# A change to a kernel

A Trainium2 kernel in raw Bass for eight cores. Each change is traced through the code before it is run; then its result is given, and at the end why.

## The inputs

From the reference program:

~~~python
D_MODEL = 2048
BATCH = 1
SEQ = 256
DEPTH = 1
GRID_W = 64
NA_HEADS = 16
NA_HEAD_DIM = 64
NA_WIDTH = NA_HEADS * NA_HEAD_DIM
NA_WIN_R = 8
NA_WIN_C = 16
GLA_HEADS = 4
GLA_DK = D_MODEL // (2 * GLA_HEADS)
GLA_DV = D_MODEL // GLA_HEADS
GLA_K = GLA_HEADS * GLA_DK
GLA_V = GLA_HEADS * GLA_DV
GLA_GATE_RANK = 16
GLA_TAU = 16.0
GLA_CHUNK = 64
PEER_HEADS = 8
PEER_NKEYS = 128
PEER_N = PEER_NKEYS * PEER_NKEYS
PEER_DKEY = 256
PEER_TOPK = 16
PEER_BLOCK = 128
PLE_DIM = 256
LN_EPS = 1e-5
DEEPNORM_ALPHA = (2.0 * DEPTH) ** 0.25
DEEPNORM_BETA = (8.0 * DEPTH) ** -0.25
IN_SPLITS = (NA_WIDTH, NA_WIDTH, NA_WIDTH, GLA_K, GLA_K, GLA_V, GLA_V, GLA_GATE_RANK, GLA_GATE_RANK, D_MODEL, D_MODEL)
IN_WIDTH = sum(IN_SPLITS)
IN_SPLIT_POINTS = tuple(int(c) for c in np.cumsum(IN_SPLITS)[:-1])
kernel_name = 'hybrid_natten_gla_peer_encoder'
_drawn_inputs = setup_inputs
def setup_inputs(seed: int = 0) -> dict:
    key = jax.random.key(seed)
    ks = jax.random.split(key, 25)
    def nrm(k, shape, scale):
        return jax.random.normal(k, shape, jnp.float32) * scale
    L, D = DEPTH, D_MODEL
    return {
        'x': nrm(ks[0], (BATCH, SEQ, D), 1.0),
        'p': nrm(ks[1], (L, BATCH, SEQ, PLE_DIM), 1.0),
        'ln_emb_g': 1.0 + nrm(ks[2], (D,), 0.02),
        'ln_emb_b': nrm(ks[3], (D,), 0.02),
        'w_in': nrm(ks[4], (L, D, IN_WIDTH), D ** -0.5),
        'b_in': nrm(ks[5], (L, IN_WIDTH), 0.01),
        'na_rpb': nrm(ks[6], (L, NA_HEADS, 2 * NA_WIN_R - 1, 2 * NA_WIN_C - 1), 0.1),
        'gla_gk_up_f': nrm(ks[7], (L, GLA_GATE_RANK, GLA_K), GLA_GATE_RANK ** -0.5),
        'gla_gk_bias_f': nrm(ks[8], (L, GLA_K), 0.01),
        'gla_gk_up_b': nrm(ks[9], (L, GLA_GATE_RANK, GLA_K), GLA_GATE_RANK ** -0.5),
        'gla_gk_bias_b': nrm(ks[10], (L, GLA_K), 0.01),
        'gla_norm_g': 1.0 + nrm(ks[11], (L, GLA_DV), 0.02),
        'w_proj_a': nrm(ks[12], (L, NA_WIDTH, D), NA_WIDTH ** -0.5),
        'w_proj_b': nrm(ks[13], (L, GLA_V, D), GLA_V ** -0.5),
        'w_out': nrm(ks[14], (L, D, D), DEEPNORM_BETA * D ** -0.5),
        'ln_a_g': 1.0 + nrm(ks[15], (L, D), 0.02),
        'ln_a_b': nrm(ks[16], (L, D), 0.02),
        'peer_wq': nrm(ks[17], (L, D, PEER_HEADS * PEER_DKEY), D ** -0.5),
        'peer_sub_keys': nrm(ks[18], (L, PEER_HEADS, 2, PEER_NKEYS, PEER_DKEY // 2), (PEER_DKEY // 2) ** -0.5),
        'peer_u': nrm(ks[19], (L, PEER_N, D), D ** -0.5),
        'peer_v': nrm(ks[20], (L, PEER_N, D), DEEPNORM_BETA),
        'w_ple': nrm(ks[21], (L, PLE_DIM, D), DEEPNORM_BETA * PLE_DIM ** -0.5),
        'w_ple_gate': nrm(ks[22], (L, D, D), D ** -0.5),
        'ln_b_g': 1.0 + nrm(ks[23], (L, D), 0.02),
        'ln_b_b': nrm(ks[24], (L, D), 0.02),
    }
def setup_inputs(seed=0):
    import zlib
    import numpy as np
    out = dict(_drawn_inputs(seed))
    spreads = {}
    factors = {'b_in': 2.969,
     'na_rpb': 2.956,
     'gla_gk_bias_f': 8.0,
     'gla_gk_bias_b': 8.0,
     'gla_norm_g': 3.68,
     'ln_b_g': 2.88,
     'ln_b_b': 2.837}
    for name, (base, spread) in spreads.items():
        noise = np.random.default_rng([zlib.crc32(name.encode()), seed]).standard_normal(out[name].shape)
        drawn = base * np.exp(spread * noise) if base else spread * noise
        out[name] = jnp.asarray(drawn.astype(out[name].dtype))
    for name, factor in factors.items():
        out[name] = (out[name] * factor).astype(out[name].dtype)
    return out
~~~

## The kernel

This version passes the check below. Parts that the changes do not touch are left out, as marked.

~~~python
from contextlib import ExitStack
import concourse.bass as bass
from concourse import mybir
CORES = 8
P = 128
D = 2048
T = 256
OWN = T // CORES
KC = D // P
FOLD = P // OWN
FW = D // FOLD
BLOCKS = T // P
NA_HEADS, NA_DIM, GRID_W, WIN_R, WIN_C = 16, 64, 64, 8, 16
NA_W = NA_HEADS * NA_DIM
GLA_HEADS, DK, DV, RANK, TAU = 4, 256, 512, 16, 16.0
GLA_K = GLA_HEADS * DK
KB = GLA_K // P
PEER_HEADS, NKEYS, TOPK = 8, 128, 16
HP = 2 * PEER_HEADS
SLOTS = PEER_HEADS * TOPK * OWN // P
PLE = 256
EPS = 1e-5
ALPHA = 2.0 ** 0.25
LOWEST = -3.0e38
MASKED = -1.0e30
DECAY_W = T + OWN
NEAR = T // GRID_W * (OWN + WIN_C // 2)
FAR = NEAR - P
C_NQ, C_NK, C_NV = 0, NA_W, 2 * NA_W
C_GQ, C_GK = 3 * NA_W, 3 * NA_W + GLA_K
C_GV = C_GK + GLA_K
C_GG = C_GV + D
C_LR = C_GG + D
C_GA = C_LR + 2 * RANK
C_GB = C_GA + D
RING = 9
TILE = D
HEAVY = {"gk": T, "nk": NEAR, "nv": NEAR}
SHARE = {"gk": 9, "nk": 5, "nv": 5}
SPREAD = ("gq", "nq", "gg", "ga", "gb", "gv", "pb")
LATE = ("pa", "wo", "wq", "pg", "ple")
TILES_OF = {"gq": 8, "nq": 8, "gk": 8, "nk": 8, "nv": 8, "gg": KC, "ga": KC, "gb": KC, "gv": KC, "pa": NA_W // P,
            "pb": KC, "wo": KC, "wq": KC, "pg": KC, "ple": PLE // P}
LEAD, TRAIL = 10, 10
IN_COLS = {"gq": C_GQ, "nq": C_NQ, "gk": C_GK, "nk": C_NK, "nv": C_NV, "gg": C_GG, "ga": C_GA, "gb": C_GB, "gv": C_GV}
IN_AT = {m: sum(TILES_OF[n] for n in list(IN_COLS)[:i]) for i, m in enumerate(IN_COLS)}
def _stream():
    lights = [(m, k) for m in SPREAD for k in range(TILES_OF[m])]
    heavies = [(m, k) for m in HEAVY for k in range(TILES_OF[m])]
    order, done, share = [], 0, 0
    for m, k in heavies:
        upto = LEAD + share * (len(lights) - TRAIL - LEAD) // sum(SHARE[n] for n, _ in heavies)
        order += lights[done:upto] + [(m, k)]
        done, share = upto, share + SHARE[m]
    order += lights[done:] + [(m, k) for m in LATE for k in range(TILES_OF[m])]
    for at, tile in ((2, ("rank", 0)), (4, ("up", 0)), (8, ("up", 1))):
        order.insert(at, tile)
    return order
STREAM = _stream()
AT = {tile: n for n, tile in enumerate(STREAM)}
DONE = {m: AT[m, n - 1] + 1 for m, n in TILES_OF.items()}
GATHERS = len(STREAM)
LIGHT = SPREAD + LATE + ("y",)
LIGHT_AT = {m: n for n, m in enumerate(LIGHT)}
LIGHT_BANK = {m: 4 + n % 2 for n, m in enumerate(LIGHT)}
SHORT = ([f"decay{n}" for n in range(2 * KB)] +
         ["gq_t", "nq_t", "att", "emb_stat", "emb_gain", "emb_shift", "row_sums"] +
         [f"att_h{n}" for n in range(KC // 4)] +
         ["norm", "na_s0", "na_s1", "na_p0", "na_p1", "o_t", "na_out", "m_t", "a_sum", "a_var", "h2_t"] +
         [f"rows{n}" for n in range(FOLD)] +
         ["pq_t", "key_scores", "b_sum", "b_var"])
SHORT_AT = {name: n for n, name in enumerate(SHORT)}
FOLDED = ["emb_g", "emb_b", "a_g", "a_b", "b_g", "b_b", "norm", "gg", "ga", "gb", "gv", "q"]
K_IDENT = 0
K_GROUP = K_IDENT + P
K_SAME = K_GROUP + P
K_TOKEN = K_SAME + P
K_MASK = K_TOKEN + OWN
K_IOTA = K_MASK + 2 * BLOCKS * OWN
K_SUMS = K_IOTA + TOPK
K_COLS = K_SUMS + BLOCKS * 2 * DECAY_W
V_GAIN, V_SHIFT = 0, KC
V_GK = 2 * KC
V_NK = V_GK + KB
V_NV = V_NK + KB
V_RANK = V_NV + KB
V_COLS = V_RANK + 1
class Line:
    def __init__(self, eng, sem, nop=False):
        self.eng, self.sem, self.n, self.nop = eng, sem, 0, nop
    def step(self, ins):
        self.n += 1
        ins.then_inc(self.sem, 1)
        self.eng.wait_ge(self.sem, self.n)
        if self.nop:
            self.eng.nop(nofuse=True)
def encoder_layer(nc, x_in, x_fold, consts, vectors, folded, na_bias, w_in, w_rank, decay_up,
                  w_proj_a, w_proj_b, w_out, p_t, w_ple, peer_wq, keys, w_ple_gate, peer_u, peer_v, out):
    F32, U32 = mybir.dt.float32, mybir.dt.uint32
    ALU, ACT, AX = mybir.AluOpType, mybir.ActivationFunctionType, mybir.AxisListType
    with ExitStack() as ctx:
        def sb(name, cols, dt=F32):
            return ctx.enter_context(nc.sbuf_tensor(name, [P, cols], dt))
        def sem(name):
            return ctx.enter_context(nc.semaphore(name))
        ring = sb("weight_ring", RING * TILE)
        const = sb("constants", K_COLS)
        vec = sb("vector_table", V_COLS)
        fold = sb("folded_tables", 3 * FW)
        xn = sb("x_normed", BLOCKS * D)
        h_t = sb("h_features", KC * T)
        logs = sb("decay_logs", 2 * BLOCKS * GLA_K)
        decay = sb("decays", 2 * KB * DECAY_W)
        k_t = sb("keys_by_feature", KB * T)
        bias = sb("na_bias_table", 4 * NEAR)
        gq = sb("gla_q", DK)
        nq = sb("na_q", 256)
# ... lines 118 to 122 left out
        y_t = sb("na_out_t", KB * OWN)
# ... lines 124 to 145 left out
        small = sb("small", 32)
        hidden = sb("hidden", 3 * SLOTS)
        gate = sb("expert_gate", SLOTS)
        experts = sb("expert_index", SLOTS, U32)
        top_i = sb("top_index", 4 * TOPK, U32)
        pair_p = sb("pair_pos", 2 * TOPK, U32)
        ranks = sb("pair_ranks", 4 * TOPK, U32)
        logs_abs = decay[:, 0:2 * BLOCKS * GLA_K]
        att_h = decay[:, 0:KC * P]
        na_v = logs[:, 0:2 * NA_W]
        na_s = logs[:, 2 * NA_W:2 * NA_W + 4 * NEAR]
        na_pt = logs[:, 3 * NA_W:3 * NA_W + 8 * P]
        na_vt = k_t[:, 0:KB * NEAR]
        key_t = xn[:, 0:HP * NKEYS]
        rows = xn[:, D:2 * D]
        scores = h_t[:, 0:4 * NKEYS]
        score_rest = h_t[:, 512:1024]
        pairs = h_t[:, 1024:1536]
        pair_rest = h_t[:, 1536:2048]
        match = h_t[:, 2048:2560]
        top_v = h_t[:, 2560:2624]
        top_f = h_t[:, 2624:2688]
        pair_v = h_t[:, 2688:2720]
        ranks_f = h_t[:, 2720:2784]
        row_col = h_t[:, 2784:2848]
        gate_sum = h_t[:, 2848:2852]
        ps = ctx.enter_context(nc.psum_tensor("psum", [P, 8 * FW], F32))
        def bank(n, a=0, b=FW, p0=0, p1=P):
            return ps[p0:p1, n * FW + a:n * FW + b]
        ident = const[:, K_IDENT:K_IDENT + P]
        same = const[:, K_SAME:K_SAME + P]
# ... lines 177 to 179 left out
        def mask(d):
            a = K_MASK + d * BLOCKS * OWN
            m = const[:, a:a + BLOCKS * OWN].rearrange("p (j i) -> p j i", j=BLOCKS)
            return m.unsqueeze(2).to_broadcast([P, BLOCKS, GLA_HEADS, OWN])
        def decay_sums(tb, d):
            a = K_SUMS + (tb * 2 + d) * DECAY_W
            return const[:, a:a + DECAY_W]
        def folded_table(name, a=0, b=FW):
            n = FOLDED.index(name)
            return 32 * (n % 4), n // 4 * FW + a, n // 4 * FW + b
        def column(at):
            return vec[:, at:at + 1]
        def slot(pos, a=0, b=TILE, p0=0, p1=P):
            s = pos % RING * TILE
            return ring[p0:p1, s + a:s + b]
# ... lines 195 to 199 left out
        tile_used, hidden_done, rows_used = sem("tile_used"), sem("hidden_done"), sem("rows_used")
        consts_set = sem("consts_set")
        dve_line, act_line, top_line = sem("dve_line"), sem("act_line"), sem("top_line")
        emb_var, emb_std, emb_shift, own_stat_ready = (sem(n) for n in ("emb_var", "emb_std", "emb_shift", "own_stat_ready"))
        normed = [sem("normed_0"), sem("normed_1")]
        turned, feat_act, feat_dve = sem("x_turned"), sem("features_act"), sem("features_dve")
        rank_taken, z_min, z_abs = (sem(n) for n in ("rank_taken", "z_min", "z_abs"))
        log_done, logs_ready, decayed = sem("log_done"), sem("logs_ready"), sem("decayed")
        short_done = sem("short_done")
        short_taken = [sem("short_taken_6"), sem("short_taken_7")]
        light_taken = [sem("light_taken_4"), sem("light_taken_5")]
        heavy_act, heavy_dve = sem("all_tokens_taken_act"), sem("all_tokens_taken_dve")
        att_ready, sums_ready, shift_ready = sem("att_ready"), sem("row_sums_ready"), sem("att_shift_ready")
        gg_sig, a_sig, b_sig, rms_done = (sem(n) for n in ("gla_gate_sig", "sig_a_ready", "sig_b_ready", "rms_done"))
        na_max, na_exp, na_probs, na_v_turned, na_v_act, na_v_dve = (sem(n) for n in (
            "na_max", "na_exp", "na_probs", "na_v_turned", "na_v_act", "na_v_dve"))
        gains_done = sem("gains_done")
        merged, ln_square, h2_ready, out_ready = (sem(n) for n in (
            "merged", "ln_square", "h2_ready", "out_ready"))
        ple_sig, rest_ready, gates_shifted, gates_exp = (sem(n) for n in (
            "ple_sig", "residual2_ready", "gates_shifted", "gates_exp"))
        experts_ready, gelu_done, weights_ready = sem("experts_ready"), sem("gelu_done"), sem("expert_weights_ready")
        out_stored = sem("out_stored")
        def short_bank(name):
            return 6 + SHORT_AT[name] % 2
        def wait_short(eng, name):
            eng.wait_ge(short_done, SHORT_AT[name] + 1)
        def wait_short_taken(eng, name):
            n = SHORT_AT[name]
            eng.wait_ge(short_taken[n % 2], n // 2 + 1)
        def wait_light_taken(eng, m):
            n = LIGHT_AT[m]
            eng.wait_ge(light_taken[n % 2], n // 2 + 1)
        emitted = []
        def short_free(pe, name):
            n = SHORT_AT[name]
            emitted.append(name)
            assert len(emitted) == n + 1
            if n >= 2:
                pe.wait_ge(short_taken[n % 2], n // 2)
        block = ctx.enter_context(nc.Block())
        @block.sync
        def _(sp):
            def source(m, k):
                whole = {"pa": w_proj_a, "pb": w_proj_b, "wo": w_out, "wq": peer_wq, "pg": w_ple_gate, "ple": w_ple}
                if m in whole:
                    return slot(AT[m, k]), whole[m][k * P:(k + 1) * P, :]
                if m in IN_AT:
                    return slot(AT[m, k]), w_in[IN_AT[m] + k]
                if m == "rank":
                    return slot(AT[m, k], 0, KC * 64), w_rank
                return slot(AT[m, k], 0, GLA_K, 32 * k, 32 * (k + 1)), decay_up[k]
            sp.dma_start(const[:, 0:K_SAME], consts[:, 0:K_SAME]).then_inc(ident_landed, 16)
            sp.dma_start(vec[:], vectors).then_inc(ident_landed, 16)
            for tt in range(BLOCKS):
                for half in range(2):
# ... lines 256 to 258 left out
            for r in range(4):
                sp.dma_start(fold[32 * r:32 * r + FOLD, :], folded[r]).then_inc(fold_landed, 16)
            for pos, (m, k) in enumerate(STREAM):
                if (m, k) == ("up", 0):
                    sp.dma_start(const[:, K_SAME:K_COLS], consts[:, K_SAME:K_COLS]).then_inc(tables_landed, 16)
                if pos >= RING:
                    sp.wait_ge(tile_used, pos - RING + 1)
                dst, src = source(m, k)
                sp.dma_start(dst, src).then_inc(landed[pos % RING], 16)
            sp.wait_ge(out_ready, 1)
            sp.dma_start(out, tmp[:]).then_inc(out_stored, 16)
            sp.wait_ge(out_stored, 16)
        @block.gpsimd
        def _(pool):
            pool.wait_ge(tile_used, AT["gk", 0])
            pool.dma_start(h_own[:], x_fold).then_inc(own_landed, 16)
            pool.dma_start(bias[:], na_bias).then_inc(own_landed, 16)
# ... lines 276 to 279 left out
            for n in range(2 * SLOTS):
                if n < RING:
                    pool.wait_ge(tile_used, GATHERS + n - RING + 1)
                elif n < SLOTS + RING:
                    pool.wait_ge(hidden_done, n - RING + 1)
# ... lines 285 to 292 left out
        def _(pe):
            def mm(dst, lhs, rhs, start, stop):
                return pe.matmul(dst, lhs, rhs, start=start, stop=stop, skip_group_check=True)
            def spread(dst, name, a=0, b=FW, stop=True):
                p, a, b = folded_table(name, a, b)
                return mm(dst, group[p:p + FOLD, :], fold[p:p + FOLD, a:b], True, stop)
            def arrive(pos):
                pe.wait_ge(landed[pos % RING], 16 * (pos // RING + 1))
            pe.wait_ge(ident_landed, 32)
            for tt in range(BLOCKS):
# ... lines 303 to 312 left out
            def low_rank():
                arrive(AT["rank", 0])
                for k in range(KC):
                    ins = mm(bank(0, 0, T, 0, 64), slot(AT["rank", 0], k * 64, (k + 1) * 64), h_t[:, k * T:(k + 1) * T],
                             k == 0, k == KC - 1)
                ins.then_inc(tile_used, 1)
            def expand(d):
                if d == 0:
                    pe.wait_ge(rank_taken, 1)
                else:
                    pe.wait_ge(z_abs, 1)
                arrive(AT["up", d])
                r = slice(32 * d, 32 * d + RANK + 1)
                for tb in range(BLOCKS):
                    for n in range(2):
                        ins = mm(bank(2 * tb + n), rank_t[r, tb * P:(tb + 1) * P],
                                 slot(AT["up", d], n * FW, (n + 1) * FW, r.start, r.stop), True, True)
                ins.then_inc(tile_used, 1)
            def own_columns(c):
                return lambda k: h_t[:, k * T:k * T + OWN]
            def blocks_of(t):
                return lambda c: lambda k: t[:, k % 4 * P + k // 4 * OWN:k % 4 * P + (k // 4 + 1) * OWN]
            def light(m, k, lhs, table):
# ... lines 336 to 349 left out
                for j in range(per):
                    for c in range(FOLD):
                        a = j * (D // 2) + c * width
                        ins = mm(bank(b, 0, width, OWN * c, OWN * (c + 1)), lhs(c)(per * k + j), slot(pos, a, a + width),
                                 table is None and k == 0, last and j == per - 1)
                ins.then_inc(tile_used, 1)
            def heavy(m, k):
                pos, tokens = AT[m, k], HEAVY[m]
                if k == 0:
                    n = list(HEAVY).index(m)
                    if n > 0:
                        pe.wait_ge(heavy_act, n)
                        pe.wait_ge(heavy_dve, n)
                    else:
                        pe.wait_ge(z_abs, 2)
                arrive(pos)
                for j in range(2):
                    kk, last = 2 * k + j, k == 7 and j == 1
                    for fb in range(KB):
                        a, o = j * (D // 2) + fb * P, fb % 2 * T
                        ins = mm(bank(fb // 2, o, o + tokens), slot(pos, a, a + P), h_t[:, kk * T:kk * T + tokens],
                                 kk == 0 and fb % 2 == 0, last)
                ins.then_inc(tile_used, 1)
            def turn(name, src, blocks, dst=None):
                b = short_bank(name)
                short_free(pe, name)
                for n in range(blocks):
                    ins = pe.transpose(bank(b, n * P, (n + 1) * P), src[:, n * P:(n + 1) * P], ident)
                ins.then_inc(short_done, 1)
            def decay_exponents(n):
                d, fb = n // KB, n % KB
                name = f"decay{n}"
                pe.wait_ge(logs_ready, 2)
                pe.wait_ge(tables_landed, 16)
                short_free(pe, name)
                for tb in range(BLOCKS):
                    a = (d * BLOCKS + tb) * GLA_K + fb * P
                    ins = mm(bank(short_bank(name), 0, DECAY_W), logs[:, a:a + P], decay_sums(tb, d), tb == 0, tb == BLOCKS - 1)
                ins.then_inc(short_done, 1)
# ... lines 389 to 401 left out
            def att_row_sums():
                pe.wait_ge(att_ready, 1)
                short_free(pe, "row_sums")
                for jb in range(BLOCKS):
                    ins = mm(bank(short_bank("row_sums"), 0, P), ones[:], att[:, jb * P:(jb + 1) * P], jb == 0, jb == BLOCKS - 1)
                ins.then_inc(short_done, 1)
            def att_of_h(n):
                name = f"att_h{n}"
                short_free(pe, name)
                for q in range(4):
                    for jb in range(BLOCKS):
                        a = jb * D + (4 * n + q) * P
                        ins = mm(bank(short_bank(name), q * P, (q + 1) * P), xn[:, a:a + P], att[:, jb * P:(jb + 1) * P],
                                 jb == 0, jb == BLOCKS - 1)
                ins.then_inc(short_done, 1)
            def own_statistics():
                pe.wait_ge(own_stat_ready, 1)
                short_free(pe, "emb_stat")
                mm(bank(short_bank("emb_stat"), 0, 2), same[0:OWN, :], own_stat[0:OWN, :], True, True).then_inc(short_done, 1)
            def short_table(job, name):
                short_free(pe, job)
                spread(bank(short_bank(job)), name).then_inc(short_done, 1)
            def na_scores(e):
                name = f"na_s{e}"
                pe.wait_ge(heavy_act, 2)
                pe.wait_ge(heavy_dve, 2)
                wait_short_taken(pe, "nq_t")
                short_free(pe, name)
                r = slice(64 * e, 64 * e + 64)
                for b in range(2):
                    for c in range(FOLD):
                        ins = mm(bank(short_bank(name), b * NEAR, (b + 1) * NEAR, OWN * c, OWN * (c + 1)),
                                 nq_t[r, b * P + c * OWN:b * P + (c + 1) * OWN],
                                 k_t[r, (2 * c + b) * T:(2 * c + b) * T + NEAR], True, True)
                ins.then_inc(short_done, 1)
            def na_turn(jb):
                name, keys_n = f"na_p{jb}", P if jb == 0 else FAR
                pe.wait_ge(na_probs, 1)
                short_free(pe, name)
                for g in range(4):
                    a = g * NEAR + jb * P
                    ins = pe.transpose(bank(short_bank(name), g * P, (g + 1) * P, 0, keys_n), na_s[:, a:a + keys_n], ident)
                ins.then_inc(short_done, 1)
            def na_turn_values():
                pe.wait_ge(heavy_act, 3)
                pe.wait_ge(heavy_dve, 3)
                for fb in range(KB):
                    pe.transpose(bank(fb // 4, fb % 4 * P, (fb % 4 + 1) * P), na_vt[:, fb * NEAR:fb * NEAR + P], ident)
                for fb in range(KB):
                    ins = pe.transpose(bank(2 + fb // 4, fb % 4 * P, (fb % 4 + 1) * P, 0, FAR),
                                       na_vt[:, fb * NEAR + P:(fb + 1) * NEAR], ident)
                ins.then_inc(na_v_turned, 1)
            def na_values():
                wait_short_taken(pe, "na_p0")
                wait_short_taken(pe, "na_p1")
                pe.wait_ge(na_v_act, 1)
                pe.wait_ge(na_v_dve, 1)
                short_free(pe, "na_out")
                n = short_bank("na_out")
                for c in range(FOLD):
                    for b in range(2):
                        for e in range(2):
                            o, h, p = (2 * c + b) * OWN, 4 * c + 2 * b + e, (2 * e + b) * P + c * OWN
                            dst = bank(n, o, o + OWN, 64 * e, 64 * e + 64)
                            v = slice(h * NA_DIM, (h + 1) * NA_DIM)
                            mm(dst, na_v[:, v], na_pt[:, p:p + OWN], True, False)
                            ins = mm(dst, na_v[0:FAR, NA_W + v.start:NA_W + v.stop],
                                     na_pt[0:FAR, 4 * P + p:4 * P + p + OWN], False, True)
                ins.then_inc(short_done, 1)
            def final_gains():
                for n, name in enumerate(("a_g", "a_b", "b_g", "b_b")):
                    ins = spread(bank(n), name)
                ins.then_inc(gains_done, 1)
            def add_groups(name, col):
                short_free(pe, name)
                mm(bank(short_bank(name), 0, 1), same, small[:, col:col + 1], True, True).then_inc(short_done, 1)
            def norm_sums(x, m, n):
                wait_light_taken(pe, m)
                add_groups(f"{x}_sum", 0)
                pe.wait_ge(ln_square, n)
                add_groups(f"{x}_var", 2)
            def repeat_rows(c):
                name = f"rows{c}"
                short_free(pe, name)
                r = slice(OWN * c, OWN * (c + 1))
                mm(bank(short_bank(name)), same[r, :], h2[r, :], True, True).then_inc(short_done, 1)
            def key_scores():
                wait_short_taken(pe, "pq_t")
                pe.wait_ge(keys_landed, 16)
                short_free(pe, "key_scores")
                n = short_bank("key_scores")
                for q in range(4):
                    for c in range(FOLD):
                        ins = mm(bank(n, q * NKEYS, (q + 1) * NKEYS, OWN * c, OWN * (c + 1)),
                                 t_b[:, q * P + c * OWN:q * P + (c + 1) * OWN],
                                 key_t[:, (4 * c + q) * NKEYS:(4 * c + q + 1) * NKEYS], True, True)
                ins.then_inc(short_done, 1)
            def gq_turned():
                wait_light_taken(pe, "gq")
                turn("gq_t", gq, 2)
            def nq_turned():
                wait_light_taken(pe, "nq")
                turn("nq_t", nq, 2)
            def o_turned():
                wait_light_taken(pe, "gv")
                turn("o_t", tmp, 4)
            def pq_turned():
                wait_light_taken(pe, "wq")
                turn("pq_t", tmp, 4)
# ... lines 511 to 519 left out
            after[first + 2].append(lambda: short_table("emb_gain", "emb_g"))
            after[first + 3].append(lambda: short_table("emb_shift", "emb_b"))
            after[first + 5].append(att_row_sums)
            for n in range(KC // 4):
                after[first + 6 + n].append(lambda n=n: att_of_h(n))
            after[first + 10].append(lambda: short_table("norm", "norm"))
            first = AT["nk", 7] + 3
            for n in range(2):
                after[first + n].append(lambda n=n: na_scores(n))
                after[first + 6 + n].append(lambda n=n: na_turn(n))
            first = AT["nv", 7] + 2
            after[first].append(na_turn_values)
            after[first + 3].append(na_values)
            after[first + 4].append(final_gains)
            for c in range(FOLD):
                after[AT["wq", 2 + 2 * c]].append(lambda c=c: repeat_rows(c))
            after[AT["pg", 0]].append(pq_turned)
            after[AT["pg", 1]].append(key_scores)
            weight_of = {"gq": (own_columns, ("q", 0, 256)), "nq": (own_columns, ("q", 256, 512)),
                         "gg": (own_columns, ("gg",)), "ga": (own_columns, ("ga",)), "gb": (own_columns, ("gb",)),
                         "gv": (lambda c: lambda k: att_h[:, k * P + c * OWN:k * P + (c + 1) * OWN], ("gv",)),
                         "pa": (lambda c: lambda k: y_t[:, k * OWN:(k + 1) * OWN], None),
                         "pb": (blocks_of(t_a), None), "wo": (blocks_of(t_b), None),
                         "wq": (blocks_of(t_a), None), "pg": (blocks_of(t_a), None),
                         "ple": (lambda c: lambda k: p_own[:, k * OWN:(k + 1) * OWN], None)}
            for pos, (m, k) in enumerate(STREAM):
                if k == 0 and m not in HEAVY:
                    if m == "gv":
                        wait_short_taken(pe, "att_h2")
                        wait_short_taken(pe, "att_h3")
                    if m == "pa":
                        wait_short_taken(pe, "na_out")
                    if m == "pb":
                        o_turned()
                        wait_short_taken(pe, "o_t")
                    if m == "ple":
                        pe.wait_ge(own_landed, 16 * 3)
                    if m == "wo":
                        pe.wait_ge(merged, 1)
                        turn("m_t", cur, 4)
                        wait_short_taken(pe, "m_t")
                    if m == "wq":
                        norm_sums("a", "wo", 1)
                        pe.wait_ge(h2_ready, 1)
                        turn("h2_t", h2, 4)
                        wait_short_taken(pe, "h2_t")
                if m == "rank":
                    low_rank()
# ... lines 568 to 577 left out
            for g in range(SLOTS):
                if g % (SLOTS // 2) == 0:
                    pe.wait_ge(weights_ready, g // (SLOTS // 2) + 1)
                pos = GATHERS + SLOTS + g
                pe.wait_ge(gathered[pos % RING], 16 * ((SLOTS + g) // RING + 1))
                for c in range(FOLD):
                    ins = mm(bank(LIGHT_BANK["y"], 0, FW, OWN * c, OWN * (c + 1)), w_sel[:, g * OWN:(g + 1) * OWN],
# ... lines 585 to 588 left out
        def _(act):
            line = Line(act, act_line)
            def taken(name, ins):
                ins.then_inc(short_taken[SHORT_AT[name] % 2], 1)
            def copy_short(name, dst, a=0, b=FW):
                wait_short(act, name)
                taken(name, act.activation(dst, bank(short_bank(name), a, b), ACT.Copy))
# ... lines 596 to 605 left out
            for g in range(4):
# ... lines 607 to 610 left out
                ins.then_inc(feat_act, 1)
            act.wait_ge(tile_used, AT["rank", 0] + 1)
            act.activation(rank_t[0:64, :], bank(0, 0, T, 0, 64), ACT.Identity,
                           bias=vec[0:64, V_RANK:V_RANK + 1]).then_inc(rank_taken, 1)
            half = BLOCKS * GLA_K
            for d in range(2):
                act.wait_ge(z_min, d + 1)
                act.activation(logs_abs[:, d * half:(d + 1) * half], ps[:, 0:half], ACT.Abs).then_inc(z_abs, 1)
            act.wait_ge(z_abs, 2)
            for d in range(2):
# ... lines 621 to 623 left out
            for d in range(2):
                v = logs_abs[:, d * half:(d + 1) * half]
                act.activation(v, v, ACT.Ln, bias=1.0).then_inc(log_done, 1)
            def take_light(m, dst, func, scale=1.0, width=FW):
                act.wait_ge(tile_used, DONE[m])
                return act.activation(dst, bank(LIGHT_BANK[m], 0, width), func, scale=scale)
            def light_out(m, ins):
                ins.then_inc(light_taken[LIGHT_AT[m] % 2], 1)
            act.wait_ge(logs_ready, 2)
            for n in range(2 * KB):
# ... lines 634 to 639 left out
                if n == 10:
                    light_out("nq", take_light("nq", nq[:], ACT.Copy, scale=NA_DIM ** -0.5, width=256))
            def take_heavy(m, at, dst, step, tokens):
                act.wait_ge(tile_used, DONE[m])
                for fb in range(KB // 2):
                    o = fb % 2 * T
                    ins = act.activation(dst[:, fb * step:fb * step + tokens], bank(fb // 2, o, o + tokens),
                                         ACT.Identity, bias=column(at + fb))
                ins.then_inc(heavy_act, 1)
            copy_short("nq_t", nq_t[:], 0, 256)
            take_light("gg", tmp[:], ACT.Sigmoid).then_inc(gg_sig, 1)
# ... lines 651 to 658 left out
            take_heavy("nk", V_NK, k_t, T, NEAR)
            act.wait_ge(na_max, 1)
            for g in range(4):
                v = na_s[:, g * NEAR:(g + 1) * NEAR]
                ins = act.activation(v, v, ACT.Exp, bias=small[:, 8 + g:9 + g], accum_out=small[:, 12 + g:13 + g])
            ins.then_inc(na_exp, 1)
            copy_short("na_p0", na_pt[:, 0:4 * P])
            wait_light_taken(act, "gg")
            act.wait_ge(tile_used, DONE["gv"])
            line.step(act.activation(tmp[:], bank(LIGHT_BANK["gv"]), ACT.Square, accum_out=small[:, 4:5]))
            act.activation(small[:, 5:6], small[:, 4:5], ACT.Sqrt, bias=eps[:], scale=1.0 / DV).then_inc(rms_done, 1)
            copy_short("o_t", t_a[:])
            wait_short(act, "na_s1")
            take_heavy("nv", V_NV, na_vt, NEAR, NEAR)
            act.wait_ge(na_v_turned, 1)
            act.activation(na_v[:, 0:NA_W], ps[:, 0:NA_W], ACT.Copy).then_inc(na_v_act, 1)
            copy_short("na_out", y_t[:], 0, KB * OWN)
            copy_short("m_t", t_b[:])
            def norm_spread(x):
                name = f"{x}_var"
                wait_short_taken(act, f"{x}_sum")
                act.activation(tmp[:], cur[:], ACT.Square, bias=small[:, 1:2], accum_out=small[:, 2:3]).then_inc(ln_square, 1)
                wait_short(act, name)
                ins = act.activation(small[:, 3:4], bank(short_bank(name), 0, 1), ACT.Sqrt, bias=eps[:], scale=1.0 / D)
                taken(name, ins)
            norm_spread("a")
            copy_short("h2_t", t_a[:])
            for c in range(FOLD):
                copy_short(f"rows{c}", rows[:, c * FW:(c + 1) * FW])
# ... lines 688 to 701 left out
        def _(dve):
            line = Line(dve, dve_line)
            def taken(name, ins):
                ins.then_inc(short_taken[SHORT_AT[name] % 2], 1)
            dve.memset(ones[:], 1.0)
# ... lines 707 to 736 left out
            for d in range(2):
                dve.wait_ge(tile_used, AT["up", d] + 1)
                dve.tensor_scalar(logs[:, d * half:(d + 1) * half], ps[:, 0:half], 0.0, None, ALU.min).then_inc(z_min, 1)
            dve.wait_ge(z_min, 2)
            for d in range(2):
# ... lines 742 to 747 left out
            wait_short_taken(dve, "gq_t")
            wait_short_taken(dve, f"decay{2 * KB - 2}")
            wait_short_taken(dve, f"decay{2 * KB - 1}")
            def light_out(m, ins):
                ins.then_inc(light_taken[LIGHT_AT[m] % 2], 1)
            def take_heavy(m, at, dst, step, tokens):
                dve.wait_ge(tile_used, DONE[m])
                for fb in range(KB // 2, KB):
                    o = fb % 2 * T
                    ins = dve.tensor_scalar(dst[:, fb * step:fb * step + tokens], bank(fb // 2, o, o + tokens),
                                            column(at + fb), None, ALU.add)
                ins.then_inc(heavy_dve, 1)
            q_heads = gq_t[:].rearrange("p (b h t) -> p h b t", b=2, h=GLA_HEADS)
            by_block = decay[:].rearrange("p (d f c) -> p d f c", d=2, c=DECAY_W)
# ... lines 762 to 768 left out
            take_heavy("gk", V_GK, k_t, T, T)
            dve.wait_ge(heavy_dve, 1)
            dve.wait_ge(heavy_act, 1)
            for d in range(2):
                v = by_block[:, d, :, 0:T]
# ... lines 774 to 777 left out
            def heads(x):
                return x[:].rearrange("p (j h i) -> p j h i", j=BLOCKS, h=GLA_HEADS)
# ... lines 780 to 784 left out
            wait_short_taken(dve, "att")
            dve.tensor_tensor(att[:], att[:], att_b[:], ALU.add).then_inc(att_ready, 1)
            wait_short(dve, "emb_stat")
            taken("emb_stat", dve.tensor_copy(fold_stat[:], bank(short_bank("emb_stat"), 0, 2)))
# ... lines 789 to 812 left out
            wait_light_taken(dve, "gg")
            wait_short(dve, "norm")
            taken("norm", dve.tensor_tensor(silu[:], silu[:], bank(short_bank("norm")), ALU.mult))
            dve.wait_ge(decayed, 1)
            take_heavy("nk", V_NK, k_t, T, NEAR)
            for e in range(2):
                name, s = f"na_s{e}", slice(2 * e * NEAR, 2 * (e + 1) * NEAR)
                wait_short(dve, name)
                taken(name, dve.tensor_tensor(na_s[:, s], bank(short_bank(name), 0, 2 * NEAR), bias[:, s], ALU.add))
            wait_short_taken(dve, "na_s0")
            wait_short_taken(dve, "na_s1")
            by_head = na_s.rearrange("p (g j) -> p g j", g=4)
            line.step(dve.tensor_reduce(small[:, 16:20], by_head, AX.X, ALU.max))
            dve.tensor_scalar(small[:, 8:12], small[:, 16:20], -1.0, None, ALU.mult).then_inc(na_max, 1)
            dve.wait_ge(na_exp, 1)
            line.step(dve.reciprocal(small[:, 20:24], small[:, 12:16]))
            dve.tensor_tensor(by_head, by_head, small[:, 20:24].unsqueeze(2).to_broadcast([P, 4, NEAR]),
                              ALU.mult).then_inc(na_probs, 1)
            wait_short(dve, "na_p1")
            taken("na_p1", dve.tensor_copy(na_pt[0:FAR, 4 * P:8 * P], bank(short_bank("na_p1"), 0, 4 * P, 0, FAR)))
            dve.wait_ge(rms_done, 1)
            wait_short_taken(dve, "norm")
            line.step(dve.reciprocal(small[:, 6:7], small[:, 5:6]))
            ins = dve.scalar_tensor_tensor(out=tmp[:], in0=bank(LIGHT_BANK["gv"]), scalar=small[:, 6:7], in1=silu[:],
                                           op0=ALU.mult, op1=ALU.mult)
            light_out("gv", ins)
            wait_short(dve, "na_s1")
            take_heavy("nv", V_NV, na_vt, NEAR, NEAR)
            dve.wait_ge(na_v_turned, 1)
            dve.tensor_copy(na_v[0:FAR, NA_W:2 * NA_W], ps[0:FAR, NA_W:2 * NA_W]).then_inc(na_v_dve, 1)
            wait_light_taken(dve, "gb")
            dve.wait_ge(tile_used, DONE["pb"])
            light_out("pb", dve.tensor_tensor(cur[:], sig_b[:], bank(LIGHT_BANK["pb"]), ALU.mult))
            wait_light_taken(dve, "ga")
            dve.wait_ge(tile_used, DONE["pa"])
            light_out("pa", dve.tensor_tensor(sig_a[:], sig_a[:], bank(LIGHT_BANK["pa"]), ALU.mult))
            wait_light_taken(dve, "pb")
            wait_light_taken(dve, "pa")
            dve.tensor_tensor(cur[:], cur[:], sig_a[:], ALU.add).then_inc(merged, 1)
            def layer_norm(x, n, gain, shift, dst, done):
                wait_short(dve, f"{x}_sum")
                ins = dve.tensor_scalar(small[:, 1:2], bank(short_bank(f"{x}_sum"), 0, 1), -1.0 / D, None, ALU.mult)
# ... lines 855 to 862 left out
                dve.scalar_tensor_tensor(out=dst[:], in0=cur[:], scalar=small[:, 7:8], in1=bank(shift),
                                         op0=ALU.mult, op1=ALU.add).then_inc(done, 1)
            dve.wait_ge(tile_used, DONE["wo"])
            wait_short_taken(dve, "emb_shift")
            ins = dve.scalar_tensor_tensor(out=cur[:], in0=h_own[:], scalar=ALPHA, in1=bank(LIGHT_BANK["wo"]),
# ... lines 868 to 871 left out
            def best16(x, left, values, index):
                top.step(dve.max(values[:, 0:8], x))
                top.step(dve.max_index(index[:, 0:8], values[:, 0:8], x))
                top.step(dve.match_replace(left, values[:, 0:8], x, LOWEST))
                top.step(dve.max(values[:, 8:16], left))
                top.step(dve.max_index(index[:, 8:16], values[:, 8:16], left))
# ... lines 878 to 910 left out
            dve.scalar_tensor_tensor(out=experts[:], in0=row_col[:, 0:2 * TOPK], scalar=float(NKEYS),
                                     in1=row_col[:, 2 * TOPK:4 * TOPK], op0=ALU.mult, op1=ALU.add).then_inc(experts_ready, 1)
            dve.wait_ge(gates_exp, 1)
            by_head16 = gate[:].rearrange("p (h k) -> p h k", h=2)
# ... lines 915 to 917 left out
            wait_light_taken(dve, "pg")
            dve.wait_ge(tile_used, DONE["ple"])
            line.step(dve.tensor_tensor(rest[:], sig_a[:], bank(LIGHT_BANK["ple"]), ALU.mult))
            line.step(dve.scalar_tensor_tensor(out=rest[:], in0=h2[:], scalar=ALPHA, in1=rest[:], op0=ALU.mult, op1=ALU.add))
            wait_short_taken(dve, f"rows{FOLD - 2}")
            wait_short_taken(dve, f"rows{FOLD - 1}")
            def expert_weights(half):
                n = SLOTS // 2
                a, b = half * n, (half + 1) * n
                dve.wait_ge(gelu_done, half + 1)
                w = hidden[:, 2 * SLOTS + a:2 * SLOTS + b]
                line.step(dve.tensor_tensor(w, hidden[:, SLOTS + a:SLOTS + b], gate[:, a:b], ALU.mult))
                dve.tensor_tensor(w_sel[:, a * OWN:b * OWN].rearrange("p (g t) -> p g t", t=OWN),
                                  token.unsqueeze(1).to_broadcast([P, n, OWN]),
                                  w.unsqueeze(2).to_broadcast([P, n, OWN]), ALU.mult).then_inc(weights_ready, 1)
            for g in range(SLOTS):
                pos = GATHERS + g
                dve.wait_ge(gathered[pos % RING], 16 * (g // RING + 1))
                dve.scalar_tensor_tensor(out=slot(pos), in0=slot(pos), scalar=1.0, in1=rows, op0=ALU.mult, op1=ALU.mult,
                                         accum_out=hidden[:, g:g + 1]).then_inc(hidden_done, 1)
# ... lines 938 to 945 left out
def _own_tokens(core):
    import numpy as np
    own = np.arange(core * OWN, (core + 1) * OWN)
    start = np.clip(own % GRID_W - WIN_C // 2, 0, GRID_W - WIN_C)
    col = np.arange(T) % GRID_W
    near = (col >= start.min()) & (col < start.min() + NEAR * GRID_W // T)
    assert near[own].all() and start.max() + WIN_C <= start.min() + NEAR * GRID_W // T
    far = ~near
    near[own] = False
    return own, np.concatenate([own, np.flatnonzero(near), np.flatnonzero(far)])
# ... lines 956 to 958 left out
    first, last = own[0], own[-1]
# ... lines 960 to 970 left out
    sums = np.zeros((2, T, DECAY_W), np.float32)
# ... lines 972 to 978 left out
def _shared(a):
# ... lines 980 to 985 left out
        at = C_LR + d * RANK
# ... lines 987 to 997 left out
    tables = {"emb_g": a["ln_emb_g"], "emb_b": a["ln_emb_b"], "a_g": a["ln_a_g"], "a_b": a["ln_a_b"],
              "b_g": a["ln_b_g"], "b_b": a["ln_b_b"], "norm": np.tile(a["gla_norm_g"].reshape(-1), FOLD),
# ... lines 1000 to 1003 left out
    tiles = []
    for m, at in IN_COLS.items():
# ... lines 1006 to 1032 left out
def kernel(**inputs):
# ... lines 1034 to 1040 left out
    args = {n: nc.dram_tensor(n, v.shape, mybir.dt.from_np(v.dtype), kind="ExternalInput").ap()
            for n, v in maps[0].items()}
    out = nc.dram_tensor("out", (P, FW), mybir.dt.float32, kind="ExternalOutput").ap()
# ... lines 1044 to 1048 left out
~~~

## The check

Each version is built for the chip and then run in the instruction-level simulator with its race detector on. The run must end, and the outputs must be finite and agree with the reference within bounds. A version can fail by a data race, a semaphore race, a deadlock, NaN or inf, wrong values, a read of memory that it has not written, or a refusal by the build. The simulator fills memory that was never written with NaN and refuses most reads of bytes that still belong to an earlier tile.

## Change 1, to the kernel above

~~~diff
--- before.py
+++ after.py
@@ -26,6 +26,7 @@
 DECAY_W = T + OWN
 NEAR = T // GRID_W * (OWN + WIN_C // 2)
 FAR = NEAR - P
+FAR_V = NA_W // FOLD
 C_NQ, C_NK, C_NV = 0, NA_W, 2 * NA_W
 C_GQ, C_GK = 3 * NA_W, 3 * NA_W + GLA_K
 C_GV = C_GK + GLA_K
@@ -66,7 +67,7 @@
 SHORT = ([f"decay{n}" for n in range(2 * KB)] +
          ["gq_t", "nq_t", "att", "emb_stat", "emb_gain", "emb_shift", "row_sums"] +
          [f"att_h{n}" for n in range(KC // 4)] +
-         ["norm", "na_s0", "na_s1", "na_p0", "na_p1", "o_t", "na_out", "m_t", "a_sum", "a_var", "h2_t"] +
+         ["norm", "na_s0", "na_s1", "na_p0", "na_p1", "o_t", "na_out", "na_out_t", "m_t", "a_sum", "a_var", "h2_t"] +
          [f"rows{n}" for n in range(FOLD)] +
          ["pq_t", "key_scores", "b_sum", "b_var"])
 SHORT_AT = {name: n for n, name in enumerate(SHORT)}
@@ -152,10 +153,9 @@
         ranks = sb("pair_ranks", 4 * TOPK, U32)
         logs_abs = decay[:, 0:2 * BLOCKS * GLA_K]
         att_h = decay[:, 0:KC * P]
-        na_v = logs[:, 0:2 * NA_W]
+        na_v = logs[:, 0:NA_W + FAR_V]
         na_s = logs[:, 2 * NA_W:2 * NA_W + 4 * NEAR]
-        na_pt = logs[:, 3 * NA_W:3 * NA_W + 8 * P]
-        na_vt = k_t[:, 0:KB * NEAR]
+        na_pt = logs[:, 3 * NA_W:3 * NA_W + 5 * P]
         key_t = xn[:, 0:HP * NKEYS]
         rows = xn[:, D:2 * D]
         scores = h_t[:, 0:4 * NKEYS]
@@ -211,8 +211,7 @@
         heavy_act, heavy_dve = sem("all_tokens_taken_act"), sem("all_tokens_taken_dve")
         att_ready, sums_ready, shift_ready = sem("att_ready"), sem("row_sums_ready"), sem("att_shift_ready")
         gg_sig, a_sig, b_sig, rms_done = (sem(n) for n in ("gla_gate_sig", "sig_a_ready", "sig_b_ready", "rms_done"))
-        na_max, na_exp, na_probs, na_v_turned, na_v_act, na_v_dve = (sem(n) for n in (
-            "na_max", "na_exp", "na_probs", "na_v_turned", "na_v_act", "na_v_dve"))
+        na_max, na_exp, na_probs = sem("na_max"), sem("na_exp"), sem("na_probs")
         gains_done = sem("gains_done")
         merged, ln_square, h2_ready, out_ready = (sem(n) for n in (
             "merged", "ln_square", "h2_ready", "out_ready"))
@@ -365,6 +364,15 @@
                 arrive(pos)
                 for j in range(2):
                     kk, last = 2 * k + j, k == 7 and j == 1
+                    if m == "nv":
+                        for n in range(2):
+                            a = j * (D // 2) + n * FW
+                            mm(bank(n), h_t[:, kk * T:kk * T + P], slot(pos, a, a + FW), kk == 0, last)
+                        for q in range(FOLD):
+                            a = j * (D // 2) + q * FAR_V
+                            ins = mm(bank(2, 0, FAR_V, FAR * q, FAR * (q + 1)), h_t[:, kk * T + P:kk * T + NEAR],
+                                     slot(pos, a, a + FAR_V), kk == 0, last)
+                        continue
                     for fb in range(KB):
                         a, o = j * (D // 2) + fb * P, fb % 2 * T
                         ins = mm(bank(fb // 2, o, o + tokens), slot(pos, a, a + P), h_t[:, kk * T:kk * T + tokens],
@@ -435,39 +443,42 @@
                                  k_t[r, (2 * c + b) * T:(2 * c + b) * T + NEAR], True, True)
                 ins.then_inc(short_done, 1)
             def na_turn(jb):
-                name, keys_n = f"na_p{jb}", P if jb == 0 else FAR
+                name = f"na_p{jb}"
                 pe.wait_ge(na_probs, 1)
                 short_free(pe, name)
+                n = short_bank(name)
                 for g in range(4):
-                    a = g * NEAR + jb * P
-                    ins = pe.transpose(bank(short_bank(name), g * P, (g + 1) * P, 0, keys_n), na_s[:, a:a + keys_n], ident)
+                    a = g * NEAR
+                    if jb == 0:
+                        ins = pe.transpose(bank(n, g * P, (g + 1) * P), na_s[:, a:a + P], ident)
+                        continue
+                    for c in range(FOLD):
+                        r = slice(OWN * c, OWN * (c + 1))
+                        ins = mm(bank(n, g * OWN, (g + 1) * OWN, r.start, r.stop), na_s[r, a + P:a + NEAR], ident[r, r],
+                                 True, True)
                 ins.then_inc(short_done, 1)
-            def na_turn_values():
-                pe.wait_ge(heavy_act, 3)
-                pe.wait_ge(heavy_dve, 3)
-                for fb in range(KB):
-                    pe.transpose(bank(fb // 4, fb % 4 * P, (fb % 4 + 1) * P), na_vt[:, fb * NEAR:fb * NEAR + P], ident)
-                for fb in range(KB):
-                    ins = pe.transpose(bank(2 + fb // 4, fb % 4 * P, (fb % 4 + 1) * P, 0, FAR),
-                                       na_vt[:, fb * NEAR + P:(fb + 1) * NEAR], ident)
-                ins.then_inc(na_v_turned, 1)
             def na_values():
                 wait_short_taken(pe, "na_p0")
                 wait_short_taken(pe, "na_p1")
-                pe.wait_ge(na_v_act, 1)
-                pe.wait_ge(na_v_dve, 1)
+                pe.wait_ge(heavy_act, 3)
+                pe.wait_ge(heavy_dve, 3)
                 short_free(pe, "na_out")
                 n = short_bank("na_out")
-                for c in range(FOLD):
-                    for b in range(2):
-                        for e in range(2):
-                            o, h, p = (2 * c + b) * OWN, 4 * c + 2 * b + e, (2 * e + b) * P + c * OWN
-                            dst = bank(n, o, o + OWN, 64 * e, 64 * e + 64)
-                            v = slice(h * NA_DIM, (h + 1) * NA_DIM)
-                            mm(dst, na_v[:, v], na_pt[:, p:p + OWN], True, False)
-                            ins = mm(dst, na_v[0:FAR, NA_W + v.start:NA_W + v.stop],
-                                     na_pt[0:FAR, 4 * P + p:4 * P + p + OWN], False, True)
+                def head(g, c):
+                    return bank(n, g * NA_DIM, (g + 1) * NA_DIM, OWN * c, OWN * (c + 1))
+                for g in range(4):
+                    for c in range(FOLD):
+                        h, p = 4 * c + g, (g % 2 * 2 + g // 2) * P + c * OWN
+                        mm(head(g, c), na_pt[:, p:p + OWN], na_v[:, h * NA_DIM:(h + 1) * NA_DIM], g == 0, False)
+                for g in range(4):
+                    for c in range(FOLD):
+                        r, f = slice(FAR * c, FAR * (c + 1)), 4 * P + (g % 2 * 2 + g // 2) * OWN
+                        v = NA_W + g * NA_DIM
+                        ins = mm(head(g, c), na_pt[r, f:f + OWN], na_v[r, v:v + NA_DIM], False, True)
                 ins.then_inc(short_done, 1)
+            def na_out_turned():
+                wait_short_taken(pe, "na_out")
+                turn("na_out_t", nq, 2)
             def final_gains():
                 for n, name in enumerate(("a_g", "a_b", "b_g", "b_b")):
                     ins = spread(bank(n), name)
@@ -528,8 +539,8 @@
                 after[first + n].append(lambda n=n: na_scores(n))
                 after[first + 6 + n].append(lambda n=n: na_turn(n))
             first = AT["nv", 7] + 2
-            after[first].append(na_turn_values)
-            after[first + 3].append(na_values)
+            after[first + 2].append(na_values)
+            after[first + 3].append(na_out_turned)
             after[first + 4].append(final_gains)
             for c in range(FOLD):
                 after[AT["wq", 2 + 2 * c]].append(lambda c=c: repeat_rows(c))
@@ -548,7 +559,7 @@
                         wait_short_taken(pe, "att_h2")
                         wait_short_taken(pe, "att_h3")
                     if m == "pa":
-                        wait_short_taken(pe, "na_out")
+                        wait_short_taken(pe, "na_out_t")
                     if m == "pb":
                         o_turned()
                         wait_short_taken(pe, "o_t")
@@ -668,11 +679,8 @@
             line.step(act.activation(tmp[:], bank(LIGHT_BANK["gv"]), ACT.Square, accum_out=small[:, 4:5]))
             act.activation(small[:, 5:6], small[:, 4:5], ACT.Sqrt, bias=eps[:], scale=1.0 / DV).then_inc(rms_done, 1)
             copy_short("o_t", t_a[:])
-            wait_short(act, "na_s1")
-            take_heavy("nv", V_NV, na_vt, NEAR, NEAR)
-            act.wait_ge(na_v_turned, 1)
-            act.activation(na_v[:, 0:NA_W], ps[:, 0:NA_W], ACT.Copy).then_inc(na_v_act, 1)
-            copy_short("na_out", y_t[:], 0, KB * OWN)
+            act.wait_ge(tile_used, DONE["nv"])
+            act.activation(na_v[:, 0:FW], bank(0), ACT.Copy).then_inc(heavy_act, 1)
             copy_short("m_t", t_b[:])
             def norm_spread(x):
                 name = f"{x}_var"
@@ -829,17 +837,22 @@
             dve.tensor_tensor(by_head, by_head, small[:, 20:24].unsqueeze(2).to_broadcast([P, 4, NEAR]),
                               ALU.mult).then_inc(na_probs, 1)
             wait_short(dve, "na_p1")
-            taken("na_p1", dve.tensor_copy(na_pt[0:FAR, 4 * P:8 * P], bank(short_bank("na_p1"), 0, 4 * P, 0, FAR)))
+            taken("na_p1", dve.tensor_copy(na_pt[:, 4 * P:5 * P], bank(short_bank("na_p1"), 0, P)))
             dve.wait_ge(rms_done, 1)
             wait_short_taken(dve, "norm")
             line.step(dve.reciprocal(small[:, 6:7], small[:, 5:6]))
             ins = dve.scalar_tensor_tensor(out=tmp[:], in0=bank(LIGHT_BANK["gv"]), scalar=small[:, 6:7], in1=silu[:],
                                            op0=ALU.mult, op1=ALU.mult)
             light_out("gv", ins)
-            wait_short(dve, "na_s1")
-            take_heavy("nv", V_NV, na_vt, NEAR, NEAR)
-            dve.wait_ge(na_v_turned, 1)
-            dve.tensor_copy(na_v[0:FAR, NA_W:2 * NA_W], ps[0:FAR, NA_W:2 * NA_W]).then_inc(na_v_dve, 1)
+            dve.wait_ge(tile_used, DONE["nv"])
+            dve.tensor_copy(na_v[:, FW:NA_W + FAR_V], ps[:, FW:NA_W + FAR_V]).then_inc(heavy_dve, 1)
+            wait_short(dve, "na_out")
+            taken("na_out", dve.tensor_copy(nq[:], bank(short_bank("na_out"), 0, 256)))
+            wait_short(dve, "na_out_t")
+            shift = vec[:, V_NV:V_NV + KB].rearrange("p (c b) -> p b c", b=2).unsqueeze(3).to_broadcast([P, 2, FOLD, OWN])
+            taken("na_out_t", dve.tensor_tensor(y_t[:].rearrange("p (c b t) -> p b c t", b=2, t=OWN),
+                                                bank(short_bank("na_out_t"), 0, 256).rearrange("p (b c t) -> p b c t", b=2, t=OWN),
+                                                shift, ALU.add))
             wait_light_taken(dve, "gb")
             dve.wait_ge(tile_used, DONE["pb"])
             light_out("pb", dve.tensor_tensor(cur[:], sig_b[:], bank(LIGHT_BANK["pb"]), ALU.mult))
~~~

### Trace

1. Hunks in order.
 - Constants: `FAR_V` = 1024/4 = 256. `SHORT` gains `na_out_t` after `na_out`.
 - Views of `logs`: `na_v` is now 0:1280 and `na_pt` 3072:3712. `na_vt` (on `k_t`) is gone.
 - Semaphores `na_v_turned`, `na_v_act` and `na_v_dve` are gone.
 - `heavy`: an `nv` branch writes banks 0, 1 and 2 with tokens on the partitions.
 - `na_turn(1)`: sixteen 32x32 matmuls. `na_turn_values` is removed.
 - `na_values`: rewritten, token-major in one short bank. `na_out_turned` is new. Their positions move, and `pa` waits on `na_out_t`.
 - ACT: one copy of bank 0. The `nv` take, the `na_v` copy and the `na_out` copy go.
 - DVE: `na_p1` copy reshaped, a copy of banks 1 and 2, `na_out` into `nq`, `na_out_t` plus bias into `y_t`.

2. Sizes. NEAR = 4*(32+8) = 160, FAR = 32, OWN = 32, FOLD = 4, KB = 8. `logs` has 4096 columns: `na_v` 0..1279, `na_s` 2048..2687, `na_pt` 3072..3711. They are disjoint and inside the tensor. No allocation grows.

3. `nv` matmuls.
 - k=0, j=0: kk=0. Bank 0 and bank 1 receive `h_t[:, 0:128]` (M=128) against slot columns 0:512 and 512:1024, start True.
 - Far: lhs `h_t[:, 128:160]` (M=32), rhs columns 256q..256q+255, output partitions 32q..32q+31 of bank 2, columns 0:256.
 - k=3, j=1: kk=7, a starts at 1024, start False. k=7, j=1: kk=15, last.
 - Does a far start erase another far group? By the Trainium skill's PSUM page, `first_mm` clears one bank on the quadrants written. Each q owns one quadrant, so nothing is lost. Banks 0 and 1 each hold one group.
 - `ins` is the last far matmul and carries `tile_used`, so the one increment per tile stays. At k==0 the waits `heavy_act` and `heavy_dve` >= 2 free banks 0 to 3 from `nk`.

4. Taking V. Both engines wait `tile_used` >= `DONE["nv"]`. ACT reads bank 0 into `na_v[:, 0:512]`; DVE reads `ps[:, 512:1280]`, which is bank 1 and the first 256 columns of bank 2, exactly what was written. No bank is shared. Each increments its heavy semaphore to 3. The old contents of `logs` were read by the decay matmuls, issued earlier on the PE, whose matmuls complete in program order, so the `tile_used` wait covers those reads.

5. Removed waits. `wait_short(..., "na_s1")` protected `k_t` while scores read it. Nothing overwrites `k_t` here now, so the wait goes with its reason. `final_gains` writes banks 0 to 3: is it still behind their readers? It runs at AT["nv",7]+6, after `na_values` at +4, which waits `heavy_act` 3 and `heavy_dve` 3, so it is.

6. `na_turn(1)`. For g=0, c=0: lhs `na_s[0:32, 128:160]`, rhs `ident[0:32, 0:32]`, giving out[m, n] = na_s[n, 128+m] at partitions 0:32, columns 0:32. For g=3, c=3: `na_s[96:128, 608:640]`, out partitions 96:128, columns 96:128. So partition 32c+m holds far key m, column 32g' + token. DVE copies all 128 partitions and 128 columns to `na_pt[:, 512:640]`, fully written.
 Can neighbouring matmuls from different row tiles collide in the bank? The skill's PSUM page quotes AWS that different row tiles may not use one bank together, yet its measured error is per bank and quadrant. Here row tile c writes only quadrant c for every g, so no quadrant receives two row tiles. A little risk is kept for the stricter wording.

7. Head order in `na_values`. Scores place head 4c+2b+e in group 2e+b. With g = 2b+e, `g % 2 * 2 + g // 2` is 2e+b. For g=1, c=0: h=1, p=256, the third block, which is e=1, b=0. For g=3, c=3: h=15, p=480. Near V is `na_v[:, h*64:...]`, reaching column 1023. Far V: partitions 32c.. hold features 256c.., so column 1024+64g is head 4c+g. Far probabilities: `na_pt[r, 512 + (2e+b)*32]`. K is 32 on both operands, with matching partitions.

8. Accumulation there. Near g=0 starts each quadrant c; near g=1..3 have start False on disjoint columns 64g. Their bits were cleared by g=0 of that quadrant, so they overwrite. Far matmuls then find bits set and add. All near matmuls precede all far ones, so no later clear occurs. Near uses K=128 and far a 32-row tile, in the same quadrant; the replaced code also mixed K=128 and K=32, but that does not settle the tile question by itself. The skill's TensorE page says matmuls start and complete in program order, and the far tile's rows are among those the near matmul uses.

9. Short numbering. na_p0 30, na_p1 31, o_t 32, na_out 33, na_out_t 34, m_t 35, a_sum 36, a_var 37, h2_t 38, rows0 39.
 - Is the emission order kept? Lights number 96. nv 7 follows light 10 + 147*76//152 = 83 lights, so pb 0 (light 80) and `o_turned` precede it. `na_turn` sits at nk 7 +9 and +10, before pb 0. `na_values` at +4 and `na_out_turned` at +5 come before pa 0 at +14; m_t follows at `wo`. The assertion holds.
 - `na_out` waits `short_taken[1]` >= 16 (na_p1). `na_out_turned` waits [1] >= 17 (na_out), then `short_free` needs [0] >= 17 (o_t, by ACT). m_t needs [1] >= 17. Each next increment lies behind the former through the PE, so mixing ACT and DVE leaves the counts unambiguous.
 - Later parities shift, but every printed use goes through the name.

10. Reuse of `nq`. It has 256 columns. ACT wrote it for light nq, PE read it in `nq_t` (17), and DVE writes it after `wait_short(dve, "na_out")`, short_done >= 34. The transpose waits on that copy's increment. Writer and readers are ordered.

11. Transpose and bias. na_out is [32c+t, 64g+d]. Block n covers g=2n, 2n+1, so n=b and the output is [64e+d, 128b+32c+t]. `y_t` wants column (2c+b)*32+t; both rearranges give p b c t with c=4. Bias column V_NV+2c+b holds feature 128(2c+b)+64e+d, matching head 4c+2b+e. Adding the bias after the weighting is exact algebra, because the probabilities were normalised over all 160 keys. The DVE instruction has one PSUM input, an fp32 SBUF output and three free dimensions. `vec` was already read through `column` on DVE.

12. Liveness. ACT: na_p0, square, o_t, then `DONE["nv"]`. DVE: na_p1, gv, then `DONE["nv"]`, na_out, na_out_t, then pb. PE reaches +4 needing both V copies, which need only nv 7. At +5 it needs DVE's na_out copy, which precedes DVE's wait for pb. `pa` needs na_out_t, also earlier on DVE. No cycle appears. `light`, and whatever waits in the left-out Pool lines, are not visible.

13. Forecast. No fault followed from the printed lines. The riskiest new accesses are the diagonal 32-row matmuls into one bank, closed by `bank(n, g * OWN, (g + 1) * OWN, r.start, r.stop)`, which pins row tile c to quadrant c, and the refill of `nq`, closed by `wait_short(dve, "na_out")`. The version is expected to pass; the residual doubt is a bank conflict or wrong values.

Verdict before the run: it passes the check (chance of passing: 87 in 100).

### Result

The version passed the check. It also gave the right result on a Trainium2 chip.

## Why change 1 passed

A near version failed with a data race:

~~~text
PsumBankConflict: PSUM bank conflict (core 0): PE WRITE(psum) and the earlier PE WRITE(psum) both use PSUM bank 7, partitions 0-31, and nothing orders them: the earlier instruction is PE instruction #978 and engine PE is only synchronized with PE instructions through #956. PSUM collision: two Tensor Engine matmuls from different row tiles (stationary operands at SBUF partitions 0 and 32, tiling mode 32x64) write the same PSUM bank quadrant (partitions 0-63 and 0-63) without ordering. The PE array runs different row tiles of one tiling mode concurrently; on trn2 this is NRT error 1004 (PSUM_COLLISION) at 4 or more fp32 columns per matmul and silently wrong sums at 1-2 columns.
[cut]
~~~

From that version to this one (the hunks that bear on the fault; 4 others are left out):

~~~diff
--- before.py
+++ after.py
@@ -465,15 +465,19 @@
                 short_free(pe, "na_out")
                 n = short_bank("na_out")
-                for c in range(FOLD):
-                    for b in range(2):
-                        for e in range(2):
-                            o, h, p = (2 * c + b) * OWN, 4 * c + 2 * b + e, (2 * e + b) * P + c * OWN
-                            dst = bank(n, o, o + OWN, 64 * e, 64 * e + 64)
-                            v = slice(h * NA_DIM, (h + 1) * NA_DIM)
-                            mm(dst, na_v[:, v], na_pt[:, p:p + OWN], True, False)
-                            r, z = slice(FAR * c, FAR * (c + 1)), NA_W + (2 * b + e) * NA_DIM
-                            f = 4 * P + (2 * e + b) * OWN
-                            ins = mm(dst, na_v[r, z:z + NA_DIM], na_pt[r, f:f + OWN], False, True)
+                def head(g, c):
+                    return bank(n, g * NA_DIM, (g + 1) * NA_DIM, OWN * c, OWN * (c + 1))
+                for g in range(4):
+                    for c in range(FOLD):
+                        h, p = 4 * c + g, (g % 2 * 2 + g // 2) * P + c * OWN
+                        mm(head(g, c), na_pt[:, p:p + OWN], na_v[:, h * NA_DIM:(h + 1) * NA_DIM], g == 0, False)
+                for g in range(4):
+                    for c in range(FOLD):
+                        r, f = slice(FAR * c, FAR * (c + 1)), 4 * P + (g % 2 * 2 + g // 2) * OWN
+                        v = NA_W + g * NA_DIM
+                        ins = mm(head(g, c), na_pt[r, f:f + OWN], na_v[r, v:v + NA_DIM], False, True)
                 ins.then_inc(short_done, 1)
+            def na_out_turned():
+                wait_short_taken(pe, "na_out")
+                turn("na_out_t", nq, 2)
             def final_gains():
                 for n, name in enumerate(("a_g", "a_b", "b_g", "b_b")):
~~~

The version could most easily have broken in the far half of `na_values`, where four 32-row tiles of the PE array write one PSUM bank.

The rule comes from the message: matmuls from different row tiles of one tiling mode must not write the same bank quadrant unordered. The PSUM page states the same collision.

The line that keeps it right is `return bank(n, g * NA_DIM, (g + 1) * NA_DIM, OWN * c, OWN * (c + 1))`. The far operands start at partition `FAR * c`, and FAR and OWN are both 32, so row tile c reaches only quadrant c, for every g.

The near version used `dst = bank(n, o, o + OWN, 64 * e, 64 * e + 64)` with `na_v[r, z:z + NA_DIM]` as stationary operand. There c moved the columns, not the partitions. `na_out` has index 33, so its bank is 7. The named tiles, at partitions 0 and 32 with mode 32x64 and output partitions 0-63, are likely the far matmuls of c=0 and c=1 with e=0.

The older kernel read `na_v[0:FAR, ...]` for every far matmul, so it used one row tile. Swapping the operands makes the output token-major, which is why `na_out_turned` and the `nq` copy are needed.

The trace in hindsight. The forecast was right. Step 6 decided it: "row tile c writes only quadrant c", though it said this of `na_turn(1)`.

The recount agrees on 96 lights, 83 before `nv` 7, short indices 30 to 39, and the `short_taken` waits of 16 and 17.

Step 8 is incomplete. It took the far tiles against the near K=128 matmuls but never the far tiles of different c against each other, which is where the near version failed. `head` closes that, and step 13 named the `na_turn` line instead.

The result settles step 6's doubt for this code: different row tiles in one bank, each in its own quadrant, passed the simulator and gave the right result on the chip. Step 12 left `light` and the unseen Pool lines open; the run ended, so no deadlock was there.

To carry over. When a change splits a matmul's contraction over 32-row tiles at different start partitions that share a PSUM bank, check that each row tile's output stays in 32-partition quadrants which no other row tile writes unordered; disjoint columns are not enough.
